# Early issue of the first four adaLN modulation rows ahead of the initial RMS norm, with the normalise/split hooks held back until the norm is done

A Trainium2 kernel in Tile, reviewed for correctness before it was run.

## The reference

~~~python
import math
import jax, jax.numpy as jnp
from jax import lax
import numpy as np
D_MODEL = 2048
BATCH = 1
SEQ = 256
DEPTH = 2
EPS = 1e-5
RWKV_HEAD = 64
RWKV_HEADS = D_MODEL // 2 // RWKV_HEAD
RWKV_DIM = RWKV_HEADS * RWKV_HEAD
DECAY_LORA = 64
ICLR_LORA = 64
GATE_LORA = 128
RWKV_LN_EPS = 64e-5
RWKV_PROJ = 3 * RWKV_DIM + DECAY_LORA + ICLR_LORA + GATE_LORA
RWKV_SPLITS = [RWKV_DIM, 2 * RWKV_DIM, 3 * RWKV_DIM, 3 * RWKV_DIM + DECAY_LORA,
               3 * RWKV_DIM + DECAY_LORA + ICLR_LORA]
GDN_HEAD = 128
GDN_HEADS = D_MODEL // 2 // GDN_HEAD
GDN_DIM = GDN_HEADS * GDN_HEAD
GDN_CONV = 4
GDN_CHUNK = 64
GDN_PROJ = 4 * GDN_DIM + 2 * GDN_HEADS
MIX_DIM = RWKV_DIM + GDN_DIM
PROJ_EVEN = RWKV_PROJ + GDN_PROJ
SSM_DINNER = 2 * D_MODEL
SSM_HEAD = 64
SSM_HEADS = SSM_DINNER // SSM_HEAD
SSM_GROUPS = 8
SSM_STATE = 128
SSM_CONV = 4
SSM_CHUNK = 128
SSM_CONV_DIM = SSM_DINNER + 2 * SSM_GROUPS * SSM_STATE
SSM_PROJ = SSM_DINNER + SSM_CONV_DIM + SSM_HEADS
FFN_HIDDEN = ((8 * D_MODEL + 767) // 768) * 256
kernel_name = "hybrid_rwkv7_gdn_mamba2_adaln"
def rms_norm(x, eps=EPS):
    xf = x.astype(jnp.float32)
    return (xf * lax.rsqrt(jnp.mean(xf * xf, -1, keepdims=True) + eps)).astype(x.dtype)
def l2_normalize(x, eps=1e-6):
    return x * lax.rsqrt(jnp.sum(x * x, -1, keepdims=True) + eps)
def ada_modulation(c, w, b):
    mod = (jax.nn.silu(c) @ w + b)[:, None, :]
    shift, scale, gate = jnp.split(mod, 3, axis=-1)
    return shift, scale, gate
def token_shift(p):
    return jnp.pad(p, ((0, 0), (1, 0), (0, 0)))[:, :-1]
def causal_conv1d(x, w, b=None):
    K, C = w.shape
    y = lax.conv_general_dilated(x, w.astype(x.dtype)[:, None, :], window_strides=(1,),
                                 padding=[(K - 1, 0)], dimension_numbers=('NWC', 'WIO', 'NWC'),
                                 feature_group_count=C)
    return y if b is None else y + b
def rwkv7_mix(p, mu, w0, w2, a0, a2, g2, k_k, k_a, r_k, ln_w, ln_b):
    p = p.astype(jnp.float32)
    B, T, _ = p.shape
    p = p + mu * (token_shift(p) - p)
    r, k, v, pw, pa, pg = jnp.split(p, RWKV_SPLITS, axis=-1)
    w = -jax.nn.softplus(-(w0 + jnp.tanh(pw) @ w2)) - 0.5
    a = jax.nn.sigmoid(a0 + pa @ a2)
    g = jax.nn.sigmoid(pg) @ g2
    heads = lambda t: t.reshape(B, T, RWKV_HEADS, RWKV_HEAD)
    kk = l2_normalize(heads(k * k_k), 1e-24)
    k = k * (1.0 + (a - 1.0) * k_a)
    r, k, v, a = heads(r), heads(k), heads(v), heads(a)
    decay = jnp.exp(-jnp.exp(heads(w)))
    b = kk * a
    def step(S, inp):
        r_t, d_t, k_t, v_t, kk_t, b_t = inp
        sa = jnp.einsum('bhvk,bhk->bhv', S, kk_t)
        S = S * d_t[:, :, None, :] - sa[..., None] * b_t[:, :, None, :] + v_t[..., None] * k_t[:, :, None, :]
        return S, jnp.einsum('bhvk,bhk->bhv', S, r_t)
    S0 = jnp.zeros((B, RWKV_HEADS, RWKV_HEAD, RWKV_HEAD), jnp.float32)
    xs = tuple(jnp.moveaxis(t, 1, 0) for t in (r, decay, k, v, kk, b))
    _, y = lax.scan(step, S0, xs)
    y = jnp.moveaxis(y, 0, 1)
    mean = jnp.mean(y, -1, keepdims=True)
    var = jnp.mean(jnp.square(y - mean), -1, keepdims=True)
    y = ((y - mean) * lax.rsqrt(var + RWKV_LN_EPS)).reshape(B, T, RWKV_DIM) * ln_w + ln_b
    y = y + (jnp.sum(r * k * r_k, -1, keepdims=True) * v).reshape(B, T, RWKV_DIM)
    return y * g
def chunk_gated_delta_rule(q, k, v, g, beta):
    B, T, H, Dk = q.shape
    Dv = v.shape[-1]
    C = GDN_CHUNK
    N = T // C
    def chunks(t):
        t = jnp.moveaxis(t, 2, 1)
        return t.reshape(B, H, N, C, *t.shape[3:])
    q, k, v, g, beta = map(chunks, (q, k, v, g, beta))
    gc = jnp.cumsum(g, axis=-1)
    causal = jnp.tril(jnp.ones((C, C), bool))
    strict = jnp.tril(jnp.ones((C, C), bool), -1)
    decay = jnp.exp(jnp.where(causal, gc[..., :, None] - gc[..., None, :], -jnp.inf))
    kb = k * beta[..., None]
    a_mat = jnp.where(strict, jnp.einsum('bhnck,bhnsk->bhncs', kb, k) * decay, 0.0)
    eye = jnp.eye(C, dtype=a_mat.dtype)
    rhs = jnp.concatenate([v * beta[..., None], kb * jnp.exp(gc)[..., None]], -1)
    sol = lax.linalg.triangular_solve(a_mat + eye, rhs, left_side=True, lower=True, unit_diagonal=True)
    u, w = sol[..., :Dv], sol[..., Dv:]
    qk = jnp.einsum('bhnck,bhnsk->bhncs', q, k) * decay
    qg = q * jnp.exp(gc)[..., None]
    g_last = gc[..., -1]
    kd = k * jnp.exp(g_last[..., None] - gc)[..., None]
    def step(S, inp):
        u_c, w_c, qk_c, qg_c, kd_c, gl_c = inp
        v_new = u_c - jnp.einsum('bhck,bhkv->bhcv', w_c, S)
        o_c = jnp.einsum('bhck,bhkv->bhcv', qg_c, S) + jnp.einsum('bhcs,bhsv->bhcv', qk_c, v_new)
        S = S * jnp.exp(gl_c)[..., None, None] + jnp.einsum('bhck,bhcv->bhkv', kd_c, v_new)
        return S, o_c
    xs = tuple(jnp.moveaxis(t, 2, 0) for t in (u, w, qk, qg, kd, g_last))
    S0 = jnp.zeros((B, H, Dk, Dv), jnp.float32)
    _, o = lax.scan(step, S0, xs)
    o = jnp.moveaxis(o, 0, 2).reshape(B, H, T, Dv)
    return jnp.moveaxis(o, 1, 2)
def gated_deltanet_mix(p, conv_w, a_log, dt_bias, norm_w):
    p = p.astype(jnp.float32)
    B, T, _ = p.shape
    qkv, z, pb, pa = jnp.split(p, [3 * GDN_DIM, 4 * GDN_DIM, 4 * GDN_DIM + GDN_HEADS], axis=-1)
    qkv = jax.nn.silu(causal_conv1d(qkv, conv_w))
    q, k, v = [t.reshape(B, T, GDN_HEADS, GDN_HEAD) for t in jnp.split(qkv, 3, axis=-1)]
    q = l2_normalize(q) * GDN_HEAD ** -0.5
    k = l2_normalize(k)
    beta = jax.nn.sigmoid(pb)
    g = -jnp.exp(a_log) * jax.nn.softplus(pa + dt_bias)
    o = chunk_gated_delta_rule(q, k, v, g, beta)
    o = rms_norm(o) * norm_w * jax.nn.silu(z.reshape(B, T, GDN_HEADS, GDN_HEAD))
    return o.reshape(B, T, GDN_DIM)
def ssd_chunked_scan(x, dt, A, bm, cm):
    B, T, H, P = x.shape
    G, S = bm.shape[2], bm.shape[3]
    Hg = H // G
    C = SSM_CHUNK
    N = T // C
    xdt = (x * dt[..., None]).reshape(B, N, C, G, Hg, P)
    a = (dt * A).reshape(B, N, C, G, Hg)
    bm = bm.reshape(B, N, C, G, S)
    cm = cm.reshape(B, N, C, G, S)
    causal = jnp.tril(jnp.ones((C, C), bool))[:, :, None, None]
    def step(state, inp):
        x_c, a_c, b_c, c_c = inp
        acum = jnp.cumsum(a_c, axis=1)
        L = jnp.exp(jnp.where(causal, acum[:, :, None] - acum[:, None, :], -jnp.inf))
        cb = jnp.einsum('blgn,bsgn->blsg', c_c, b_c)
        y = jnp.einsum('blsg,blsgh,bsghp->blghp', cb, L, x_c)
        y = y + jnp.einsum('blgn,bghpn->blghp', c_c, state) * jnp.exp(acum)[..., None]
        a_last = acum[:, -1]
        w_s = jnp.exp(a_last[:, None] - acum)
        state = state * jnp.exp(a_last)[..., None, None] + jnp.einsum('bsgn,bsgh,bsghp->bghpn', b_c, w_s, x_c)
        return state, y
    xs = tuple(jnp.moveaxis(t, 1, 0) for t in (xdt, a, bm, cm))
    state0 = jnp.zeros((B, G, Hg, P, S), jnp.float32)
    _, y = lax.scan(step, state0, xs)
    return jnp.moveaxis(y, 0, 1).reshape(B, T, H, P)
def mamba2_mix(h, w_in, conv_w, conv_b, dt_bias, a_log, d_skip, norm_w, w_out):
    B, T, _ = h.shape
    zxbcdt = (h @ w_in).astype(jnp.float32)
    z, xbc, dt = jnp.split(zxbcdt, [SSM_DINNER, SSM_DINNER + SSM_CONV_DIM], axis=-1)
    xbc = jax.nn.silu(causal_conv1d(xbc, conv_w, conv_b))
    xs, bm, cm = jnp.split(xbc, [SSM_DINNER, SSM_DINNER + SSM_GROUPS * SSM_STATE], axis=-1)
    xs = xs.reshape(B, T, SSM_HEADS, SSM_HEAD)
    bm = bm.reshape(B, T, SSM_GROUPS, SSM_STATE)
    cm = cm.reshape(B, T, SSM_GROUPS, SSM_STATE)
    dt = jax.nn.softplus(dt + dt_bias)
    y = ssd_chunked_scan(xs, dt, -jnp.exp(a_log), bm, cm)
    y = y + xs * d_skip[:, None]
    y = (y.reshape(B, T, SSM_DINNER) * jax.nn.silu(z)).reshape(B, T, SSM_GROUPS, SSM_DINNER // SSM_GROUPS)
    y = rms_norm(y).reshape(B, T, SSM_DINNER) * norm_w
    return y.astype(h.dtype) @ w_out
def swiglu(h, w1, w3, w2):
    return (jax.nn.silu(h @ w1) * (h @ w3)) @ w2
def setup_inputs(seed: int = 0) -> dict:
    key = jax.random.key(seed)
    ks = iter(jax.random.split(key, 64))
    nrm = lambda shape, s: jax.random.normal(next(ks), shape, jnp.float32) * s
    uni = lambda shape, lo, hi: jax.random.uniform(next(ks), shape, jnp.float32, lo, hi)
    NE = (DEPTH + 1) // 2
    NO = DEPTH // 2
    def dt_bias(shape):
        dt = jnp.exp(uni(shape, math.log(1e-3), math.log(1e-1)))
        return dt + jnp.log(-jnp.expm1(-dt))
    return {
        "x": nrm((BATCH, SEQ, D_MODEL), 1.0),
        "c": nrm((BATCH, D_MODEL), 1.0),
        "ada_mix_w": nrm((DEPTH, D_MODEL, 3 * D_MODEL), 0.5 * D_MODEL ** -0.5),
        "ada_mix_b": nrm((DEPTH, 3 * D_MODEL), 0.02),
        "ada_ffn_w": nrm((DEPTH, D_MODEL, 3 * D_MODEL), 0.5 * D_MODEL ** -0.5),
        "ada_ffn_b": nrm((DEPTH, 3 * D_MODEL), 0.02),
        "hg_w_in": nrm((NE, D_MODEL, PROJ_EVEN), D_MODEL ** -0.5),
        "hg_w_out": nrm((NE, MIX_DIM, D_MODEL), MIX_DIM ** -0.5),
        "rwkv_mu": uni((NE, RWKV_PROJ), 0.0, 1.0),
        "rwkv_w0": uni((NE, RWKV_DIM), -6.0, -0.5),
        "rwkv_w2": nrm((NE, DECAY_LORA, RWKV_DIM), 0.5 * DECAY_LORA ** -0.5),
        "rwkv_a0": nrm((NE, RWKV_DIM), 0.1),
        "rwkv_a2": nrm((NE, ICLR_LORA, RWKV_DIM), ICLR_LORA ** -0.5),
        "rwkv_g2": nrm((NE, GATE_LORA, RWKV_DIM), GATE_LORA ** -0.5),
        "rwkv_k_k": 0.85 + nrm((NE, RWKV_DIM), 0.02),
        "rwkv_k_a": 1.0 + nrm((NE, RWKV_DIM), 0.02),
        "rwkv_r_k": nrm((NE, RWKV_HEADS, RWKV_HEAD), 0.1),
        "rwkv_ln_w": 1.0 + nrm((NE, RWKV_DIM), 0.02),
        "rwkv_ln_b": nrm((NE, RWKV_DIM), 0.02),
        "gdn_conv_w": nrm((NE, GDN_CONV, 3 * GDN_DIM), GDN_CONV ** -0.5),
        "gdn_a_log": jnp.log(uni((NE, GDN_HEADS), 1.0, 16.0)),
        "gdn_dt_bias": dt_bias((NE, GDN_HEADS)),
        "gdn_norm_w": 1.0 + nrm((NE, GDN_HEAD), 0.02),
        "ssm_w_in": nrm((NO, D_MODEL, SSM_PROJ), D_MODEL ** -0.5),
        "ssm_conv_w": nrm((NO, SSM_CONV, SSM_CONV_DIM), SSM_CONV ** -0.5),
        "ssm_conv_b": nrm((NO, SSM_CONV_DIM), 0.02),
        "ssm_dt_bias": dt_bias((NO, SSM_HEADS)),
        "ssm_a_log": jnp.log(uni((NO, SSM_HEADS), 1.0, 16.0)),
        "ssm_d": 1.0 + nrm((NO, SSM_HEADS), 0.02),
        "ssm_norm_w": 1.0 + nrm((NO, SSM_DINNER), 0.02),
        "ssm_w_out": nrm((NO, SSM_DINNER, D_MODEL), SSM_DINNER ** -0.5),
        "ffn_w1": nrm((DEPTH, D_MODEL, FFN_HIDDEN), D_MODEL ** -0.5),
        "ffn_w3": nrm((DEPTH, D_MODEL, FFN_HIDDEN), D_MODEL ** -0.5),
        "ffn_w2": nrm((DEPTH, FFN_HIDDEN, D_MODEL), FFN_HIDDEN ** -0.5),
        "final_norm_w": 1.0 + nrm((D_MODEL,), 0.02),
    }
def reference(x, c, ada_mix_w, ada_mix_b, ada_ffn_w, ada_ffn_b, hg_w_in, hg_w_out,
              rwkv_mu, rwkv_w0, rwkv_w2, rwkv_a0, rwkv_a2, rwkv_g2, rwkv_k_k, rwkv_k_a,
              rwkv_r_k, rwkv_ln_w, rwkv_ln_b, gdn_conv_w, gdn_a_log, gdn_dt_bias, gdn_norm_w,
              ssm_w_in, ssm_conv_w, ssm_conv_b, ssm_dt_bias, ssm_a_log, ssm_d, ssm_norm_w,
              ssm_w_out, ffn_w1, ffn_w3, ffn_w2, final_norm_w):
    for i in range(DEPTH):
        j = i // 2
        shift, scale, gate = ada_modulation(c, ada_mix_w[i], ada_mix_b[i])
        h = rms_norm(x) * (1.0 + scale) + shift
        if i % 2 == 0:
            p = h @ hg_w_in[j]
            y_a = rwkv7_mix(p[..., :RWKV_PROJ], rwkv_mu[j], rwkv_w0[j], rwkv_w2[j], rwkv_a0[j],
                            rwkv_a2[j], rwkv_g2[j], rwkv_k_k[j], rwkv_k_a[j], rwkv_r_k[j],
                            rwkv_ln_w[j], rwkv_ln_b[j])
            y_b = gated_deltanet_mix(p[..., RWKV_PROJ:], gdn_conv_w[j], gdn_a_log[j],
                                     gdn_dt_bias[j], gdn_norm_w[j])
            y = jnp.concatenate([y_a, y_b], axis=-1).astype(x.dtype) @ hg_w_out[j]
        else:
            y = mamba2_mix(h, ssm_w_in[j], ssm_conv_w[j], ssm_conv_b[j], ssm_dt_bias[j],
                           ssm_a_log[j], ssm_d[j], ssm_norm_w[j], ssm_w_out[j])
        x = x + gate * y
        shift, scale, gate = ada_modulation(c, ada_ffn_w[i], ada_ffn_b[i])
        h = rms_norm(x) * (1.0 + scale) + shift
        x = x + gate * swiglu(h, ffn_w1[i], ffn_w3[i], ffn_w2[i])
    return rms_norm(x) * final_norm_w
_first_inputs = setup_inputs
def setup_inputs(seed=0):
    import zlib
    import numpy as np
    out = dict(_first_inputs(seed))
    spreads = {}
    factors = {'rwkv_w2': 8.0,
     'rwkv_a0': 8.0,
     'rwkv_k_k': 8.0,
     'rwkv_k_a': 8.0,
     'rwkv_ln_w': 8.0,
     'rwkv_ln_b': 8.0,
     'gdn_a_log': 4.443,
     'gdn_norm_w': 8.0,
     'ssm_conv_b': 7.712,
     'ssm_d': 8.0,
     'ssm_norm_w': 8.0,
     'final_norm_w': 2.873}
    for name, (base, spread) in spreads.items():
        noise = np.random.default_rng([zlib.crc32(name.encode()), seed]).standard_normal(out[name].shape)
        drawn = base * np.exp(spread * noise) if base else spread * noise
        out[name] = __import__('jax').numpy.asarray(drawn.astype(out[name].dtype))
    for name, factor in factors.items():
        out[name] = (out[name] * factor).astype(out[name].dtype)
    return out
_narrow_inputs = setup_inputs
def setup_inputs(seed=0):
    out = dict(_narrow_inputs(seed))
    wider = {'ada_ffn_b': 4.32,
     'rwkv_k_k': 6.2,
     'rwkv_ln_w': 4.14,
     'rwkv_ln_b': 3.93,
     'gdn_a_log': 12.0,
     'gdn_dt_bias': 10.46,
     'gdn_norm_w': 5.87,
     'ssm_d': 4.22,
     'ssm_norm_w': 3.84,
     'final_norm_w': 3.3}
    for name, times in wider.items():
        mean = out[name].mean()
        out[name] = (mean + times * (out[name] - mean)).astype(out[name].dtype)
    return out
_drawn_inputs = setup_inputs
def setup_inputs(seed=0):
    import zlib
    import numpy as np
    out = dict(_drawn_inputs(seed))
    spreads = {}
    factors = {}
    for name, (base, spread) in spreads.items():
        noise = np.random.default_rng([zlib.crc32(name.encode()), seed]).standard_normal(out[name].shape)
        drawn = base * np.exp(spread * noise) if base else spread * noise
        out[name] = __import__('jax').numpy.asarray(drawn.astype(out[name].dtype))
    for name, factor in factors.items():
        out[name] = (out[name] * factor).astype(out[name].dtype)
    return out
~~~

## The kernel before

This version passed the check below.

Parts that the change does not touch are left out, as marked.

~~~python
import math
from contextlib import ExitStack
import numpy as np
import concourse.bass as bass
import concourse.tile as tile
from concourse import mybir
from concourse._compat import with_exitstack
F32 = mybir.dt.float32
F32R = mybir.dt.float32r
AF = mybir.ActivationFunctionType
ALU = mybir.AluOpType
AX = mybir.AxisListType
PSUM = bass.MemoryType.PSUM
DRAM = bass.MemoryType.DRAM
P = 128
T = 256
KT = 16
NH = 44
NHH = 22
EPS = 1e-5
KAPPA = -0.5 * math.exp(-0.5)
_COLS = [
# ... lines 23 to 26 left out
COL = {}
# ... lines 28 to 31 left out
NPRM = _n
_ROWS = [("gal", 8), ("gdt", 8), ("sal", 64), ("sdt", 64)]
ROW = {}
# ... lines 35 to 38 left out
NROW = _n
_CST = [("ident", 128), ("tri", 128), ("gmask", 256), ("lvl8", 64), ("lvl16", 64), ("blk2", 64), ("ones", 64)]
CST = {}
# ... lines 42 to 45 left out
NCST = _n
ORDER0 = [(q[0], int(q[1:])) for q in "r0 r1 z0 g0 r2 r3 g1 r4 z1 r5 g2 r6 r7 g3 z2 z3".split()]
LATENCY = 4.0
_AT = {q: i + (0.5 if q[0] == "z" else LATENCY) for i, q in enumerate(k + str(j) for k, j in ORDER0)}
YORDER0 = sorted(range(KT), key=lambda q: _AT[f"r{q}"] if q < 8 else max(_AT[f"g{q // 2 - 4}"], _AT[f"z{q // 2 - 4}"]))
CUTS = [0, 9, 12, 16]
FIRST0 = "gates v0 la lg r0 k0 r1 k1 v1 V0 Q0 K0 z0 z1".split()
def _names0():
    out = list(FIRST0)
    for k, j in ORDER0:
# ... lines 56 to 59 left out
        else:
            q = [f"z{2 * j}", f"z{2 * j + 1}"]
        out += [z for z in q if z not in out]
    return out
NAMES0 = _names0()
KE = 14
KM = 8
SLAB0, SLAB1, SLABF = len(FIRST0), 7, 8
STEP = 1
LAG = 4
SOON = 1000.0
INI = 6
RAW = 5
PIECE = 8
LEAD = 2
PARTS = 3
WORK0 = 6
WORK1 = 10
IDLE = 500.0
ADAS = 2
FILL = -500.0
LATE = 2000.0
DUE = 1.0
QUEUE = 0.0
EARLY = 48
PADS = 3
BURST = (3,)
SPARE = 3
FLIGHT = 4
INVERSES = 4
AHEAD = -600.0
BACKLOG = 4000.0
# ... lines 92 to 140 left out
def prepare(i):
# ... lines 142 to 155 left out
    ], 1)
    d["rows"] = np.concatenate([
        i["gdn_a_log"][0], i["gdn_dt_bias"][0], i["ssm_a_log"][0], i["ssm_dt_bias"][0]])[None, :]
    d["cst"] = _constants()
# ... lines 160 to 209 left out
class Clock:
# ... lines 211 to 231 left out
    def keys(self, x):
        b = getattr(x, "bass_ap", None)
        if b is None:
            return []
        q = b.tensor
        name = self.alias.get(q.name, q.name)
        ap = list(b.ap)
        if not name.startswith(("h", "y", "x", "t", "g", "R", "M")) or len(ap) < 2:
            return [name]
        f = 1
        for k in list(q.shape)[1:]:
            f *= k
        o = b.offset % f
        e = o + sum((k - 1) * st for st, k in ap[1:])
        return [(name, z) for z in range(o // 256, e // 256 + 1)]
    def cost(self, i, name):
# ... lines 248 to 260 left out
        if e == t.DVE:
            ps = any(getattr(getattr(x, "bass_ap", None), "tensor", None) is not None
                     and x.bass_ap.tensor.name.startswith("bank") for x in list(i.outs) + list(i.ins))
            if name in ("tensor_scalar", "tensor_copy") and not ps:
                return 65.0 + 0.53 * n
            return (130.0 if name == "scalar_tensor_tensor" else 70.0) + 1.05 * n
# ... lines 267 to 271 left out
    def issue(self, i, name):
# ... lines 273 to 275 left out
        for x in i.ins:
            for k in self.keys(x):
                w = self.wr.get(k)
                if w is not None:
                    t = max(t, w[0] + self.lag(w[1], e))
        for x in i.outs:
            for k in self.keys(x):
                for d in (self.wr, self.rd):
                    w = d.get(k)
                    if w is not None:
                        t = max(t, w[0] + self.lag(w[1], e))
        if dma:
# ... lines 288 to 302 left out
class Ordered:
# ... lines 304 to 306 left out
    def __getattr__(self, name):
        f = getattr(self._eng, name)
        def call(*a, **k):
            n = len(self._tc.nc.cur_bb.bb.instructions)
            r = f(*a, **k)
            for i in self._tc.nc.cur_bb.bb.instructions[n:]:
                p = self._last.get(i.engine)
                if p is not None:
                    self._tc.add_manual_dep(
# ... lines 316 to 322 left out
class Chain:
    def __init__(self, gen, after):
        self.gen, self.after = gen, after
        self.ready, self.done, self.wait, self.running = 0.0, False, None, False
@with_exitstack
def trunk(ctx: ExitStack, tc: tile.TileContext, I, out):
    nc = tc.nc
    clock = Clock()
    V, S, G, PE, SP = (Ordered(tc, e, clock) for e in (nc.vector, nc.scalar, nc.gpsimd, nc.tensor, nc.sync))
    pool = lambda name, bufs=1, **k: ctx.enter_context(tc.tile_pool(name=name, bufs=bufs, **k))
# ... lines 333 to 339 left out
    ET = mybir.EngineType
# ... lines 341 to 351 left out
    banks = [pp_.tile([P, 512], F32, name=f"bank{q}") for q in range(8)]
# ... lines 353 to 355 left out
    mine = [[]]
    def bank(keep=False, spare=SPARE):
        if keep and len(mine) == 1:
            force(lambda: len(busy) < 8 - spare)
        q = min((q for q in range(8) if q not in busy),
                key=lambda q: clock.since(bname[q]))
        busy.add(q)
        if not keep:
            mine[-1].append(q)
        return banks[q]
    def release(*ts):
        for t in ts:
            if isinstance(t, list):
# ... lines 369 to 371 left out
                t = t[0]
            busy.discard(next(q for q in range(8) if banks[q] is t))
    def step(c):
        mine.append([])
# ... lines 376 to 379 left out
        except StopIteration:
            c.done = True
            chains.remove(c)
        c.running = False
        c.ready = max(clock.mark, c.ready)
        clock.mark = m
        busy.difference_update(mine.pop())
    def blocked(c):
        return c.running or any(not a.done for a in c.after) or (c.wait is not None and not c.wait())
    def run():
        again = True
        while again:
            again = False
            pe = clock.at(ET.PE)
            for c in list(chains):
# ... lines 395 to 406 left out
    def force(stop):
        while not stop():
            c = min((c for c in chains if not blocked(c)), key=lambda c: c.ready)
            fill_ada(c.ready - IDLE)
            step(c)
    def drain():
        force(lambda: not chains)
    x_in = tc.tile_pool(name="xin", bufs=1, side="right", reuse_waits="tile")
    x0 = x_in.__enter__().tile([P, KT, T], F32, name="xin")
    cst = cp.tile([P, NCST], F32, name="cst")
    prm = cp.tile([P, NPRM], F32, name="prm")
    rows = cp.tile([P, NROW], F32, name="rows")
    silc = cp.tile([P, 2048], F32, name="silc")
    SP.dma_start(silc, I["crow"].to_broadcast([P, 2048]))
    S.dma_start(x0, I["xT"])
    S.dma_start(cst, I["cst"])
    S.dma_start(prm, I["prm"])
    S.activation(silc, silc, AF.Silu)
    hhi = cp.tile([P, KT, T], F32R, name="hhi")
    hlo = cp.tile([P, KT, T], F32R, name="hlo")
    h2 = (hhi, hlo)
    def K(name, n=None):
        w = dict(_CST)[name] if n is None else n
        return cst[:, CST[name]:CST[name] + w]
    zeros = cp.tile([P, 1], F32R, name="zeros")
    S.activation(zeros, cst[:, CST["blk2"] + 2:CST["blk2"] + 3], AF.Copy)
    ident, tri = K("ident"), K("tri")
    ones1 = K("ones", 64)
    gmask = cst[:, CST["tri"]:CST["tri"] + 384]
    def prc(name, j=0, n=1):
        return prm[:, COL[name] + j:COL[name] + j + n]
    def rowc(name):
        o = ROW[name]
        return rows[:, o:o + dict(_ROWS)[name]]
    half_neg = cp.tile([P, 4], F32, name="half_neg")
    G.memset(half_neg, -0.5)
    half_pos = cp.tile([P, 4], F32, name="half_pos")
    G.memset(half_pos, 0.5)
    mod = cp.tile([P, 4, 48], F32, name="mod")
    seq, adaq = [], []
    def pieces(phase):
        r, o = [], 0
        for n in sizes(phase):
            r.append(("w", I[phase][o:o + n * P * P].rearrange("(p f) -> p f", p=P), n))
            o += n * P * P
        return r
    def plan(w, adas):
        a = [r + (e,) for r in adas for e in range(2)]
        adaq.extend(r + (len(seq) + int(DUE * i * len(w) / len(a)),) for i, r in enumerate(a))
        seq.extend(w)
    ada_of = lambda l, qs: [(l, q, n) for q in qs for n in range(16)]
    w0, wf1 = pieces("in0"), pieces("ffn1")
    for n in range(KT + 1):
        if n < KT:
            seq.extend(("a", 0, r, n) for r in (1, 0))
        if n > 0:
            seq.extend(w0.pop(0) for _ in halves(SLAB0))
    plan(w0 + pieces("out0"), ada_of(0, (2,)) + ada_of(1, (1, 0)))
    plan(pieces("ffn0"), ada_of(1, (2,)) + ada_of(2, (1, 0, 2)))
    plan(pieces("in1") + pieces("out1"), ada_of(3, (1, 0)))
    plan(wf1[:88], ada_of(3, (2,)))
    plan(wf1[88:], [])
    rawt = [wp.tile([P, 1024], F32, name=f"raw{q}") for q in range(RAW)]
    rname = [name_of(t) for t in rawt]
    rfree = list(range(RAW))
    ini = ExitStack()
    inip = ini.enter_context(tc.tile_pool(name="ini", bufs=1, reuse_waits="tile"))
    init = [inip.tile([P, 2, 1024], F32, name=f"ini{q}") for q in range(INI)]
    iname = [name_of(t) for t in init]
    ifree = list(range(INI))
    st = {"raw": 0, "item": 0, "off": 0}
    lows = []
    raws, parts, known, sums = {}, [], set(), {}
    after_ada = {}
    adat = [wp.tile([P, 1024], F32, name=f"adat{q}") for q in range(ADAS)]
    aname = [name_of(t) for t in adat]
    adas = []
    def load_ada(t, l, r, n, e):
        SP.dma_start(t, I["ada"][l, 16 * r + n, e])
    def issue_raw(upto=-1):
        while st["raw"] < len(seq):
            it = seq[st["raw"]]
            free, names = (rfree, rname) if it[0] == "w" else (ifree, iname)
            if not free:
                return
            q = min(free, key=lambda q: clock.since(names[q]))
            if st["raw"] > upto and clock.since(names[q]) > clock.at(ET.PE) + QUEUE:
                return
            free.remove(q)
            if it[0] == "w":
                SP.dma_start(rawt[q][:, :it[2] * P], it[1])
            else:
                l, r, n = it[1:]
                SP.dma_start(init[q], I["ada"][l, 16 * r + n].rearrange("e p f -> p e f"))
            raws[st["raw"]] = q
            st["raw"] += 1
    def free_raw(q):
        rfree.append(q)
        issue_raw()
    def issue_ada():
        while adaq and len(adas) < ADAS and adaq[0][4] <= st["item"] + EARLY:
            q = next(q for q in range(ADAS) if q not in [a[0] for a in adas])
            if adas and clock.since(aname[q]) > clock.at(ET.PE) + QUEUE:
                return
            adas.append((q,) + adaq.pop(0))
            load_ada(adat[q], *adas[-1][1:5])
    def ada_half(t, l, r, n, e):
        if e == 0:
            sums[l, r, n] = cp.tile([P, 1], F32, tag="adap", name=nm("adap"), bufs=6)
        pt = sums[l, r, n]
        o = mod[:, l, 16 * r + n:16 * r + n + 1] if e else pt
        V.tensor_tensor_reduce(t, t, silc[:, 1024 * e:1024 * (e + 1)], 1.0,
                               pt if e else prc("adab", 48 * l + 16 * r + n), ALU.mult, ALU.add, o)
        if e:
            if r == 1:
                V.tensor_scalar(o, o, 1.0, None, ALU.add)
            known.add((l, r, n))
    def fill_ada(until=None):
        issue_ada()
        while adas:
            q, l, r, n, e, due = adas[0]
            v = clock.at(ET.DVE)
            if until is None:
                until = clock.at(ET.PE) + (LATE if due <= st["item"] else FILL)
            if v > until or clock.since(aname[q]) > until:
                return
            take_ada()
    def take_ada():
        q = adas.pop(0)
        ada_half(adat[q[0]], *q[1:5])
        issue_ada()
    def modc(l, r, n):
        while (l, r, n) not in known:
            if not adas:
                q = adaq[0][:4] + (0,)
                adaq[0] = q
                issue_ada()
            take_ada()
        return mod[:, l, 16 * r + n:16 * r + n + 1]
    def split_next():
        while st["item"] < len(seq):
            i = st["item"]
            issue_raw(i)
            force(lambda: st["raw"] > i)
            it, q = seq[i], raws[i]
            if it[0] == "a":
                raws.pop(i)
                st["item"] += 1
                l, r, n = it[1:]
                t = init[q].rearrange("p e f -> p (e f)")
                o = mod[:, l, 16 * r + n:16 * r + n + 1]
                V.tensor_tensor_reduce(t, t, silc, 1.0, prc("adab", 48 * l + 16 * r + n), ALU.mult, ALU.add, o)
                if r == 1:
                    V.tensor_scalar(o, o, 1.0, None, ALU.add)
                known.add((l, r, n))
                ifree.append(q)
                issue_raw()
                hook(it[1:4])
                if not after_ada:
                    hook()
                continue
            n = min(PIECE, it[2] - st["off"])
            if 0 < it[2] - st["off"] - n < PIECE // 2:
                n = (it[2] - st["off"] + 1) // 2
            a, b = st["off"] * P, (st["off"] + n) * P
            hi = wp.tile([P, PIECE * P], F32R, tag="whi", name=nm("whi"), bufs=PARTS)
            lo = wp.tile([P, PIECE * P], F32R, tag="wlo", name=nm("wlo"), bufs=PARTS)
            S.activation(hi[:, :b - a], rawt[q][:, a:b], AF.Copy)
            parts.append((hi, lo, n))
            st["off"] += n
            end = st["off"] == it[2]
            if end:
                st["off"] = 0
                st["item"] += 1
                raws.pop(i)
            lows.append((hi, lo, a, b, q, end))
            return
    def low_parts():
        while lows:
            hi, lo, a, b, q, end = lows.pop(0)
            V.tensor_tensor(lo[:, :b - a], rawt[q][:, a:b], hi[:, :b - a].bitcast(F32), ALU.subtract)
            if end:
                free_raw(q)
    hooks = []
    def hook(row=None):
        while hooks:
            hooks.pop(0)()
        if row in after_ada:
            hooks.append(after_ada.pop(row))
    def prefetch():
        while len(parts) < PARTS - 1 and st["item"] < len(seq):
            split_next()
    def lin_tile(ps, act, kts, first=True, last=True):
        lin_tiles([ps], act, kts, [first], [last])
    def lin_tiles(pss, act, kts, first, last):
        kts = list(kts)
        units = [(ps, kt, f and kt == kts[0], z and kt == kts[-1])
                 for ps, f, z in zip(pss, first, last) for kt in kts]
        while units:
            hi, lo, n = next_piece()
            m = len(kts) if any(first) and len(pss) > 1 else n
            for i in range(0, n, m):
                products(units[i:i + m], hi, lo, i, act)
            del units[:n]
    def next_piece():
        if not parts:
            split_next()
        low_parts()
        piece = parts.pop(0)
        while len(parts) < PARTS - 2 and st["item"] < len(seq):
            split_next()
        return piece
    def products(units, hi, lo, o, act):
        ahi, alo = act
        n = len(units)
        lag = min(LAG, n)
        w = lambda t, i: t[:, (o + i) * P:(o + i + 1) * P]
        for i in range(n + lag):
            if i < n:
                ps, kt, a, z = units[i]
                PE.matmul(ps, w(hi, i), ahi[:, kt, :], start=a, stop=False)
                PE.matmul(ps, w(hi, i), alo[:, kt, :], start=False, stop=False)
            if i >= lag:
                ps, kt, a, z = units[i - lag]
                PE.matmul(ps, w(lo, i - lag), ahi[:, kt, :], start=False, stop=z)
            if i % STEP == STEP - 1 or i == n + lag - 1:
                low_parts()
                issue_raw()
                run()
                if max(clock.at(ET.DVE), clock.at(ET.Activation)) < clock.at(ET.PE) + SOON:
                    prefetch()
                fill_ada()
    def clear(b):
        PE.matmul(b, zeros.to_broadcast([P, P]), zeros.to_broadcast([P, 512]), start=True, stop=False)
    def lin_slab(ps, act, ahead):
        last = {name_of(p): i for i, p in enumerate(ps)}
        for q in last:
            clear(banks[bname.index(q)])
        n = LEAD + 1
        for kt in range(KT):
            for k in range(n + 1) if kt == 0 else (kt + n,):
                for i, q in enumerate((k, k - 1)):
                    if 0 <= q < KT:
                        ahead(q, i)
            units = [(p, kt, False, kt == KT - 1 and last[name_of(p)] == i) for i, p in enumerate(ps)]
            while units:
                hi, lo, w = next_piece()
                products(units[:w], hi, lo, 0, act)
                del units[:w]
    def split(hi, lo, src):
        S.activation(hi, src, AF.Copy)
        V.tensor_tensor(lo, src, hi.bitcast(F32), ALU.subtract)
    def rpow(o, ps, n, scale, eps, expo=half_neg):
        t = mp.tile([P, 4], F32, tag="rpow", name=nm("rpow"), bufs=4)
# ... lines 661 to 666 left out
    def sum_sq(sq):
        if "a" not in sqa:
            sqa["a"] = cp.tile([P, T], F32, tag="sqacc", name=nm("sqacc"), bufs=1)
# ... lines 670 to 672 left out
    def rstd_x():
# ... lines 674 to 677 left out
        r = cp.tile([P, 2], F32, tag="rstd", name=nm("rstd"), bufs=2)
# ... lines 679 to 683 left out
    def scaled(l, t, x, kt):
        S.activation(t[:, kt, :], x[:, kt, :], AF.Copy, scale=modc(l, 1, kt))
    def shifted(l, u, kt, stage):
        sh = modc(l, 0, kt)
        if stage == 0:
            S.activation(hhi[:, kt, :], u, AF.Identity, bias=sh)
        else:
            V.scalar_tensor_tensor(hlo[:, kt, :], u, sh, hhi[:, kt, :].bitcast(F32), ALU.add, ALU.subtract)
    def norm_mod(l, t):
        rb = rstd_x()
        t = xt[t]
        def ahead(kt, stage):
# ... lines 696 to 699 left out
            shifted(l, t[:, kt, :], kt, stage)
            if stage and kt == KT - 1:
                release(rb)
        return ahead
    def out_tiles(l, m, ps, x, nxt=None):
        ms = range(m, m + len(ps))
        for o, m in zip(ps, ms):
            V.scalar_tensor_tensor(x[:, m, :], o, modc(l, 2, m), x[:, m, :], ALU.mult, ALU.add)
        if nxt is None:
            return
        last = nxt[0] == 4
# ... lines 711 to 713 left out
        sq = [mp.tile([P, T], F32, tag="sq", name=nm("sq"), bufs=1) if last else nxt[1][:, m, :] for m in ms]
# ... lines 715 to 722 left out
    def ffn(l, x, told, tnew):
# ... lines 724 to 727 left out
        with tc.tile_pool(name=f"ffn{l}", bufs=1, reuse_waits="tile") as fp:
            ghi = fp.tile([P, NHH, T], F32R, name=f"ghi{l}")
            glo = fp.tile([P, NHH, T], F32R, name=f"glo{l}")
            for half in range(2):
                for jj in range(NHH):
# ... lines 733 to 738 left out
                    s = fp.tile([P, T], F32, tag="fs", name=nm("fs"), bufs=2)
                    g = fp.tile([P, T], F32, tag="fg", name=nm("fg"), bufs=2)
# ... lines 741 to 751 left out
    class Claim:
# ... lines 753 to 760 left out
        def put(self, *vs):
            for v in vs:
                i = next(i for i, o in enumerate(self.owner) if o[0] is v)
                self.free.append(self.owner.pop(i)[1])
        def end(self):
# ... lines 766 to 772 left out
    def fill(pool, mx, name, shape, n, zero=None):
        pool.clear()
        for q in range(n):
            pool.append(mx.tile(shape, F32, name=f"{name}{q}"))
            if zero is not None:
                G.memset(zero(pool[-1]), 0.0)
    MS = P * P + P
    zheld = {8: [], 16: []}
    class Slot:
        def __init__(self, q, mx):
            self.big = mx.tile([P, 4 * T + 2 * 258], F32, name=f"Big{q}")
            self.a = mx.tile([P, 512], F32, name=f"Ra{q}")
            self.b = mx.tile([P, 512], F32, name=f"Rb{q}")
            self.sm = [mx.tile([P, 12], F32, name=f"sm{q}_{i}") for i in range(4)]
    class Inverse:
        def __init__(self, q, ip):
            self.q = slice(64 * (q % 2), 64 * (q % 2) + 64)
            self.scrA = dr.tile([4 * MS], F32, name=f"scrA{q}")
            self.scrU = dr.tile([4 * MS], F32, name=f"scrU{q}")
            self.nAT = ip.tile([P, 512], F32, name=f"nAT{q}")
            self.U = ip.tile([P, 512], F32, name=f"U{q}")
            self.Tm = ip.tile([P, 512], F32, name=f"Tm{q}")
# ... lines 795 to 801 left out
    def tri_inverse(zt, sl):
# ... lines 803 to 806 left out
        L, W, X = U[sl.q, 64:128], U[sl.q, 0:64], Tm[sl.q, 0:64]
# ... lines 808 to 827 left out
        for b in (8, 16):
# ... lines 829 to 831 left out
            z = zt[b]
            yield lambda: not zheld[b]
            zheld[b].append(1)
            ps = bank()
# ... lines 836 to 890 left out
    def conv_silu(rel, items):
        pads = yield from take(pfree, len(items))
        ws = yield from claim(len(items))
        tl = []
        for (o, src, w, bias), c in zip(items, pads):
            y = ws.get()
            S.activation(c[:, 3:], src, AF.Copy)
            if bias is None:
                S.activation(y, src, AF.Copy, scale=w[3])
            else:
                S.activation(y, src, AF.Identity, scale=w[3], bias=bias)
            tl.append((o, w, c, y))
        release(*rel)
# ... lines 904 to 929 left out
    def open_x(name):
        xg[name] = tc.tile_pool(name=name, bufs=1, side="right", reuse_waits="tile")
        x = xg[name].__enter__().tile([P, KT, T], F32, name=name)
# ... lines 933 to 936 left out
    def layer0(pss):
        with tc.tile_pool(name="y0", bufs=1, reuse_waits="tile") as yp:
            ymix = yp.tile([P, KT, T], F32, name="ymix0")
            part = yp.tile([P, KE - KM, T], F32, name="part0")
            c = CUTS[-2]
            with tc.tile_pool(name="mi0", bufs=1, reuse_waits="tile") as ip, \
                    tc.tile_pool(name="mx0", bufs=1, reuse_waits="tile") as mx:
# ... lines 944 to 952 left out
                drain()
            x = open_x("x0")
            load_x = lambda m: SP.dma_start(x[:, m:m + 4, :], I["xT"][:, m:m + 4, :])
            for m in (0, KM):
                load_x(m)
            t = open_x("t0")
            partial(c, KT, ymix, chain_of, pss)
            for m in (4, KM + 4):
# ... lines 961 to 973 left out
    def half(b, i):
        return b[:, i * T:(i + 1) * T]
    def both(ps, kts, first, last):
        if len(kts) <= 4:
            lin_tiles([half(ps, i) for i in range(2)], h2, kts, [first] * 2, last)
        else:
            for i in range(2):
                lin_tile(half(ps, i), h2, kts, first, last[i])
    def partial(a, b, ymix, chain_of, pss):
        force(lambda: all(c.done for q in YORDER0[a:b] for c in chain_of[q]))
        for kt in range(a, b):
            split(hhi[:, kt, :], hlo[:, kt, :], ymix[:, YORDER0[kt], :])
        for m in range(KM // 2):
            if a == 0:
                pss.append(bank(True))
                clear(pss[-1])
            both(pss[m], range(a, b), False, [False, b == KT])
    def mixer0(ymix, mx, ip, pss):
        zt = {b: ip.tile([P, 512], F32, name=f"z{b}") for b in (8, 16)}
# ... lines 993 to 1010 left out
        pre = mx.tile([P, 26 + 16 + 8], F32, name="pre0")
# ... lines 1012 to 1016 left out
        oka = mx.tile([P, 8], F32, name="oka")
# ... lines 1018 to 1039 left out
        la = mx.tile([P, T], F32, name="la")
        lg = mx.tile([P, T], F32, name="lg")
# ... lines 1042 to 1100 left out
    def rwkv_pair(j, src, rel, la, lg, lora, hp, mx, ip, zt, ymix):
# ... lines 1102 to 1113 left out
        th3 = n2(thw)
        S.activation(th3[:, :, 1:], n2(pa[:, 0:T]), AF.Tanh, scale=0.5, bias=hw0[:, jc])
        S.activation(ta, pa[:, T:2 * T], AF.Tanh, scale=0.5, bias=ha0[:, jc])
        V.tensor_scalar(th3[:, :, 1:], th3[:, :, 1:], 1.0, None, ALU.add)
        for n in range(2):
# ... lines 1119 to 1122 left out
        c3, cc3 = n2(c), n2(cc)
        V.tensor_tensor(cc3, c3, c3[:, :, 64:65].to_broadcast([P, 2, 129]), ALU.subtract)
        f = sl.sm[0][:, 0:2]
        V.tensor_tensor(f[:, 0:1], cc[:, 128:129], c[:, 129 + 64:129 + 65], ALU.add)
# ... lines 1127 to 1136 left out
        AQ = sl.a
# ... lines 1138 to 1143 left out
        yield
        S.activation(ta, ta, AF.Identity, scale=hka[:, jc], bias=oka[:, jc])
        rk = ta
        V.tensor_tensor(rk, k, ta, ALU.mult)
# ... lines 1148 to 1170 left out
        GM = sl.big[:, 0:1536].rearrange("p (m c) -> p m c", m=4)
# ... lines 1172 to 1184 left out
        U = iv.U
        RS, y = nAT[:, 0:T], nAT[:, T:2 * T]
        bv, g2, S0 = iv.Tm[:, 0:T], iv.Tm[:, T:T + P], iv.Tm[:, T + P:2 * T]
        R, SA = RS[:, 0:P], RS[:, P:T]
# ... lines 1189 to 1193 left out
        for n in range(2):
            ns = slice(n * P, (n + 1) * P)
            pr = bank()[:, 0:P]
            if n == 1:
                mm(pr, AQ4[:, 1, 0, :], S0, True, False)
            for h in range(2):
                hs = slice(64 * h, 64 * h + 64)
# ... lines 1201 to 1213 left out
            if n == 0:
                pst = bank()[:, 0:P]
                mm(pst, tok[:, 384:512], tok[:, 0:P], True, False)
                mm(pst, tok[:, 256:384], SA, False, True)
                for h in range(2):
                    hs = slice(64 * h, 64 * h + 64)
                    S.activation(S0[hs, hs], pst[hs, hs], AF.Copy, scale=f[hs, 1:2])
            py = ps_y[:, ns]
            if n == 1:
                mm(py, AQ4[:, 1, 1, :], S0, True, False)
            for h in range(2):
                m = 2 * n + h
                o = lambda c: py[c, 64 * h:64 * h + 64]
                ts = slice(n * P + 64 * h, n * P + 64 * h + 64)
                mm2(o, GM[:, m, 2 * P:3 * P], tok[:, ts], n == 0, False)
                mm2(o, GM[:, m, 0:P], SA[:, 64 * h:64 * h + 64], False, n == 0 or h == 1)
            if n == 0:
                yield
# ... lines 1232 to 1239 left out
        yield
        V.tensor_tensor(h4(yc), h4(y), st_[:, 0:4].unsqueeze(2).to_broadcast([P, 4, 64]), ALU.subtract)
        S.activation(ysq, yc, AF.Square)
        V.tensor_reduce(st_[:, 4:8], h4(ysq), AX.X, ALU.add)
# ... lines 1244 to 1251 left out
        yf = RS
        S.activation(yf, ps_o[:, 0:T], AF.Identity, scale=prc("lnw", j), bias=prc("lnb", j))
        V.tensor_tensor(yf, yf, ps_o[:, T:2 * T], ALU.add)
        pg = bank()
# ... lines 1256 to 1259 left out
    def gdn_gates(mx, src, rel, g0):
        t = lambda s, n=16: mx.tile([P, n], F32, name="gg" + s)
# ... lines 1262 to 1284 left out
        scr = dr.tile([16, P], F32, name="gscr")
# ... lines 1286 to 1293 left out
        wse = t("wse", 8)
        V.tensor_tensor(wse, lastr, gcc[:, 0:8], ALU.subtract)
        S.activation(wse, wse, AF.Exp)
        g0["g"] = beta, gcc, egc, negc, wse, scr
# ... lines 1298 to 1302 left out
    def gdn_pair(j, own, g0, mx, ip, zt, ymix):
# ... lines 1304 to 1310 left out
        for i in range(2):
# ... lines 1312 to 1314 left out
            E = half(iv.Tm, i)
# ... lines 1316 to 1322 left out
            for n in range(2):
                S.activation(E[:, n * P:(n + 1) * P], E[:, n * P:(n + 1) * P], AF.Relu, scale=-1.0,
                             bias=gcc[:, 8 * n + h:8 * n + h + 1])
            S.activation(E, E, AF.Exp, scale=-1.0)
            V.tensor_tensor(n2(E), n2(E), tri.unsqueeze(1).to_broadcast([P, 2, P]), ALU.mult)
# ... lines 1328 to 1366 left out
        U = iv.U
# ... lines 1368 to 1445 left out
    def layer1(x, told):
# ... lines 1447 to 1450 left out
        with tc.tile_pool(name="y1", bufs=1, reuse_waits="tile") as yp:
            ymix = yp.tile([P, 32, T], F32, name="ymix1")
            with tc.tile_pool(name="mx1", bufs=1, reuse_waits="tile") as mx:
                mixer1(ymix, mx, pss)
                for kt in range(KT):
                    split(hhi[:, kt, :], hlo[:, kt, :], ymix[:, kt, :])
                for m in range(16):
                    ps = bank(True)
# ... lines 1459 to 1463 left out
            with tc.tile_pool(name="yo1", bufs=1, reuse_waits="tile") as fp:
                yhi = fp.tile([P, KT, T], F32R, name="yhi1")
                ylo = fp.tile([P, KT, T], F32R, name="ylo1")
# ... lines 1467 to 1473 left out
    def mixer1(ymix, mx, pss):
        fill(wfree, mx, "w", [P, 260], WORK1)
        fill(pfree, mx, "pad", [P, T + 3], PADS, lambda q: q[:, 0:3])
        t1 = lambda s, n: mx.tile([P, n], F32, name="s1" + s)
        pre = [t1(s, n) for s, n in (("hdt", 128), ("ac", 128), ("wsd", 64))]
        scr = dr.tile([P, P], F32, name="sscr")
        prev = spawn(ssd_steps(pss.pop(0), pre, scr))
        t = lambda s, n=T, b=1, tag=None: mx.tile([P, n], F32, tag="m" + (tag or s), name=nm("m" + s), bufs=b)
# ... lines 1482 to 1548 left out
    def ssd_steps(pr, pre, scr):
# ... lines 1550 to 1565 left out
        V.tensor_copy(ac, ps2[:, 0:128])
        V.tensor_tensor(wsd, ps2[:, 128:192], ac[:, 0:64], ALU.subtract)
        S.activation(wsd, wsd, AF.Exp)
        yield
# ... lines 1570 to 1575 left out
    def ssd_group(g, bT, cT, xs, pre, t, ymix, zs):
# ... lines 1577 to 1579 left out
        M = t("ar", 2048, 1)
# ... lines 1581 to 1606 left out
        V.scalar_tensor_tensor(n2(cbm), n2(ps[:, 0:T]), 0.25, tri.unsqueeze(1).to_broadcast([P, 2, P]),
                               ALU.mult, ALU.mult)
        btok = t("btok", P)
        S.activation(btok, ps[:, 256:384], AF.Copy, scale=0.5)
        for n in range(2):
            for h in range(8):
                q = n * 8 + h
                S.activation(M[:, q * P:(q + 1) * P], M[:, q * P:(q + 1) * P], AF.Relu, scale=-1.0,
                             bias=ac[:, 64 * n + 8 * g + h:64 * n + 8 * g + h + 1])
            yield
        G.tensor_tensor(h8(ce), h8(ce), cT[:, P:T].unsqueeze(1).to_broadcast([P, 8, P]), ALU.mult)
        yield
        pst = bank()
        mm(pst, btok, xw, True, True)
        state = t("state", 512, 1)
        S.activation(state, pst, AF.Copy, scale=0.5)
        yield
        for n in range(2):
            ns = slice(n * 1024, (n + 1) * 1024)
            S.activation(M[:, ns], M[:, ns], AF.Exp, scale=-1.0)
            Mn = h8(M[:, ns])
            V.tensor_tensor(Mn, Mn, cbm[:, n * P:(n + 1) * P].unsqueeze(1).to_broadcast([P, 8, P]),
                            ALU.mult)
            yield
        yield lambda: len(zs) > g and all(c.done for c in zs[g])
        sd2 = t("sd2", 4, 2)
        V.tensor_scalar(sd2, prc("sd", 4 * g, 4), 0.5, None, ALU.mult)
        for i2 in range(2):
            psy = bank(True)
            for i in range(2):
                for n in range(2):
                    for e in range(2):
                        h = 4 * i2 + 2 * i + e
                        q = n * 8 + h
                        o = psy[64 * e:64 * e + 64, i * T + n * P:i * T + (n + 1) * P]
                        xd = xdt[:, n * 512 + h * 64:n * 512 + (h + 1) * 64]
                        mm(o, xd, M[:, q * P:(q + 1) * P], True, n == 0)
                    if n == 1:
                        for e in range(2):
                            h = 4 * i2 + 2 * i + e
                            o = psy[64 * e:64 * e + 64, i * T + P:i * T + 2 * P]
                            mm(o, state[:, h * 64:(h + 1) * 64], ce[:, h * P:(h + 1) * P], False, True)
                if i == 0:
                    yield
            for i in range(2):
                q = 2 * i2 + i
                o, y = xs[:, q * T:(q + 1) * T], ymix[:, 4 * g + q, :]
                V.scalar_tensor_tensor(o, o, sd2[:, q:q + 1], psy[:, i * T:(i + 1) * T], ALU.mult, ALU.add)
                V.tensor_tensor(y, y, o, ALU.mult)
            release(psy)
            yield
    t0 = open_x("tin")
    pq = bank(True)
    for kt in range(KT):
        S.activation(t0[:, kt, :], x0[:, kt, :], AF.Square)
    for n in range(2):
        for kt in range(KT):
            mm(pq[:, 64 * n:64 * n + 64], t0[:, kt, n * P:(n + 1) * P], ones1, kt == 0, kt == KT - 1)
    r0 = cp.tile([P, 2], F32, tag="rstd", name=nm("rstd"), bufs=2)
    rpow(r0, pq[:, 0:128:64], 2, 1.0 / 2048, EPS)
    release(pq)
    pq = bank(True)
    bcast_tok(pq, r0)
    rb0 = inip.tile([P, T], F32, name="rb0")
    S.activation(rb0, pq[:, 0:T], AF.Copy)
    release(pq)
    S.dma_start(rows, I["rows"].to_broadcast([P, NROW]))
    for kt in range(KT):
        G.tensor_tensor(x0[:, kt, :], x0[:, kt, :], rb0, ALU.mult)
    def first(kt):
        def f():
            u = t0[:, kt, :]
            S.activation(u, x0[:, kt, :], AF.Identity, scale=modc(0, 1, kt), bias=modc(0, 0, kt))
            S.activation(hhi[:, kt, :], u, AF.Copy)
            G.tensor_tensor(hlo[:, kt, :], u, hhi[:, kt, :].bitcast(F32), ALU.subtract)
        return f
    for kt in range(KT):
        after_ada[(0, 0, kt)] = first(kt)
    pss, pre_ = [bank(True, 1) for q in range(SLAB0 // 2)], {}
    for i, q in enumerate(FIRST0):
        if i % 2 == 0:
            share = [pss[i // 2], 2]
        pre_[q] = (pss[i // 2][:, i % 2 * T:(i % 2 + 1) * T], share)
    lin_slab([pre_[q][0] for q in FIRST0], h2, lambda kt, stage: None)
    ini.close()
    close_x("tin")
    x_in.__exit__(None, None, None)
    x = layer0(pre_)
    ffn(1, x, "t0", "t0b")
    layer1(x, "t0b")
    ffn(3, x, "t1", None)
    rb = rstd_x()
    for q in range(4):
        o = x[:, 4 * q:4 * q + 4, :]
        V.tensor_tensor(o, o, rb[:, 0:T].unsqueeze(1).to_broadcast([P, 4, T]), ALU.mult)
        SP.dma_start(out[:, 4 * q:4 * q + 4, :], o)
    close_x("x0")
def kernel(**inputs):
    import concourse.bacc as bacc
    from concourse.bass_utils import run_bass_kernel_spmd
    d = prepare(inputs)
    nc = bacc.Bacc("TRN2", target_bir_lowering=False, num_devices=1)
    aps = {k: nc.dram_tensor("in_" + k, v.shape, F32, kind="ExternalInput").ap() for k, v in d.items()}
    out = nc.dram_tensor("out_0", (P, KT, T), F32, kind="ExternalOutput").ap()
    with tile.TileContext(nc) as tc:
        trunk(tc, aps, out)
    r = run_bass_kernel_spmd(nc, [{"in_" + k: v for k, v in d.items()}], core_ids=[0])
    y = r.results[0]["out_0"]
    return np.ascontiguousarray(y.transpose(1, 0, 2).reshape(2048, T).T)[None]
~~~

## The change

The first adaLN modulation rows depend only on `c` and the ada weights, not on the norm of `x`. The change therefore reduces four of them on the Vector engine before the sum of squares, the rstd and the broadcast are emitted, by means of a row budget in `split_next`. The callbacks that scale, shift and split `x0` into `hhi`/`hlo` need the normalised `x0`, so a `hold` flag keeps them queued until the multiplication by `rb0` has been emitted. After that the slab of first projections should run as before, with its first rows already available.

~~~diff
--- before.py
+++ after.py
@@ -473,9 +473,9 @@
     inip = ini.enter_context(tc.tile_pool(name="ini", bufs=1, reuse_waits="tile"))
     init = [inip.tile([P, 2, 1024], F32, name=f"ini{q}") for q in range(INI)]
     iname = [name_of(t) for t in init]
     ifree = list(range(INI))
-    st = {"raw": 0, "item": 0, "off": 0}
+    st = {"raw": 0, "item": 0, "off": 0, "hold": True}
     lows = []
     raws, parts, known, sums = {}, [], set(), {}
     after_ada = {}
     adat = [wp.tile([P, 1024], F32, name=f"adat{q}") for q in range(ADAS)]
@@ -542,10 +542,14 @@
                 adaq[0] = q
                 issue_ada()
             take_ada()
         return mod[:, l, 16 * r + n:16 * r + n + 1]
-    def split_next():
+    def split_next(rows=None):
         while st["item"] < len(seq):
+            if rows is not None:
+                rows -= 1
+                if rows < 0:
+                    return
             i = st["item"]
             issue_raw(i)
             force(lambda: st["raw"] > i)
             it, q = seq[i], raws[i]
@@ -588,9 +592,9 @@
             if end:
                 free_raw(q)
     hooks = []
     def hook(row=None):
-        while hooks:
+        while hooks and not st["hold"]:
             hooks.pop(0)()
         if row in after_ada:
             hooks.append(after_ada.pop(row))
     def prefetch():
@@ -1655,8 +1659,18 @@
                 V.tensor_tensor(y, y, o, ALU.mult)
             release(psy)
             yield
     t0 = open_x("tin")
+    def first(kt):
+        def f():
+            u = t0[:, kt, :]
+            S.activation(u, x0[:, kt, :], AF.Identity, scale=modc(0, 1, kt), bias=modc(0, 0, kt))
+            S.activation(hhi[:, kt, :], u, AF.Copy)
+            G.tensor_tensor(hlo[:, kt, :], u, hhi[:, kt, :].bitcast(F32), ALU.subtract)
+        return f
+    for kt in range(KT):
+        after_ada[(0, 0, kt)] = first(kt)
+    split_next(4)
     pq = bank(True)
     for kt in range(KT):
         S.activation(t0[:, kt, :], x0[:, kt, :], AF.Square)
     for n in range(2):
@@ -1672,17 +1686,9 @@
     release(pq)
     S.dma_start(rows, I["rows"].to_broadcast([P, NROW]))
     for kt in range(KT):
         G.tensor_tensor(x0[:, kt, :], x0[:, kt, :], rb0, ALU.mult)
-    def first(kt):
-        def f():
-            u = t0[:, kt, :]
-            S.activation(u, x0[:, kt, :], AF.Identity, scale=modc(0, 1, kt), bias=modc(0, 0, kt))
-            S.activation(hhi[:, kt, :], u, AF.Copy)
-            G.tensor_tensor(hlo[:, kt, :], u, hhi[:, kt, :].bitcast(F32), ALU.subtract)
-        return f
-    for kt in range(KT):
-        after_ada[(0, 0, kt)] = first(kt)
+    st["hold"] = False
     pss, pre_ = [bank(True, 1) for q in range(SLAB0 // 2)], {}
     for i, q in enumerate(FIRST0):
         if i % 2 == 0:
             share = [pss[i // 2], 2]
~~~

## The check

The check is the build for the chip, then a run in the instruction-level simulator with its race detector on. The run must end, and the outputs must be finite and agree with the reference within bounds. The ways it can end:

A. it passes
B. a data race: two accesses to the same memory (SBUF, PSUM or DRAM) that nothing orders, a PSUM bank conflict among them
C. a semaphore race: a wait that different increments can meet, or an increment or clear that is not ordered with a wait and can change what the wait sees
D. deadlock or hang: instructions wait on each other for ever, whether the build finds the cycle, the simulator stops, or the run times out
E. NaN or inf turns up in an output or on the way
F. wrong values: finite, but they differ from the reference by more than the check allows
G. a read of memory that was never written or still holds another tile's data, or an access out of bounds
H. the build refuses the kernel: no space, an operand or instruction that the hardware rules do not allow, or a check of the builder such as low-precision accumulation
I. the chip stops the program with an error

## The review, before the run

**Row budget.** `seq` starts with `a(1,0) a(0,0)` for n=0. For n=1 it has `a(1,1) a(0,1)`, then the weight items for kt=0, then `a(1,2) a(0,2)`, and so on. `split_next(4)` counts 4→3→2→1→0 and returns when the count goes negative. It consumes exactly items 0 to 3 and splits no weight item. Each of these rows has a free `ini` buffer (`INI = 6`), and `issue_raw(i)` makes `st["raw"] > i`. `force` therefore never takes `min` over an empty chain list. Safe.

**Operands of the early rows.** `silc` has been through Silu, `prm` has been loaded, and `mod` is written per column. All are ordinary Tile dependencies. The parameter `rows` only shadows the tile of that name. `t0` is opened before the closures are built. Safe.

**PSUM.** `pq` is taken and released as before. Seven banks are kept with `spare=1`, so the seventh request sees 6 < 7. `clear` opens each bank with `start=True`, and the slab adds with `start=False`. Unchanged.

**Hooks: the doubtful place.** `hhi[:, kt, :]` and `hlo[:, kt, :]` are first written by `first(kt)`, which runs only from `hook`. `hook` is called only while an `"a"` item is being processed.

Before the change:
- `a(0,0)` queues `first(0)`.
- `a(1,1)` runs it, still ahead of the kt=0 weights.
- `a(0,1)` queues `first(1)`.
- `a(1,2)` runs that, ahead of the kt=1 weights.

After the change, items 0 to 3 go by with `st["hold"]` True:
- Item 1 queues `first(0)`.
- Item 2 calls `hook`, but `while hooks and not st["hold"]` blocks it.
- Item 3 queues `first(1)`.

Then `st["hold"] = False` is set, and nothing flushes the queue. No `hook()` call follows, and neither the bank requests nor the building of `pre_` reaches one.

`lin_slab` then starts with a no-op `ahead`. At kt=0 `next_piece` finds `parts` empty and calls `split_next()`, which starts at item 4. That is a weight item, so it splits and returns without reaching `hook`. The top-up `while len(parts) < PARTS - 2` (fewer than 1) takes one more piece. `SLAB0` is 14 blocks and a raw tile holds 1024/128 = 8, so kt=0 has at least two weight items. The second piece is item 5, again without a hook.

`products` then emits, at i=0, `PE.matmul(ps, w(hi, i), ahi[:, kt, :], start=a, stop=False)` and its `alo` twin with kt=0. At this point in program order nothing has written `hhi` or `hlo`; both are fresh `cp` tiles. The earliest rescue is `prefetch()` after that pair. It can reach item 6, `a(1,2)`, and run `first(0)` and `first(1)`. That is too late for unit 0, the `gates` column. If the `SOON` test declines, all seven units of the piece read unwritten operands.

Tile cannot repair this. It derives dependencies from program order, so the matmul has no writer to wait for, and the later activation becomes a write after a read. The slot of `hhi` is also assigned at its first write, which now comes after its first read. If the read reaches the simulator, it is of memory that was never written. As "PSUM — Partial Sum Buffer" in the Trainium skill describes, later matmuls only add to the bank, so a wrong product would stay in the sum.

For kt ≥ 1 the order holds: `first(1)` runs at item 6, before items 8 and 9. Only kt=0 is exposed.

**Other risks.** Every engine access still goes through Tile, so an unordered race or a semaphore fault is unlikely. A scheduler stall over the unallocated tile, or NaN being the first thing reported, are the main alternatives. No numerics changed.

Least trust: the gap between `st["hold"] = False` and the first matmul of `lin_slab`.

A 0.06, B 0.02, C 0.01, D 0.08, E 0.17, F 0.05, G 0.57, H 0.03, I 0.01

Forecast: G

## The result

The version read memory that it had not written, or went out of bounds.

~~~text
RuntimeError: Attempt to read data for sbuf tensor hhi_90 (id: 11) accessed memory that's uninitialized
~~~

## The repair

A later version passed the same check. Against the failing version:

~~~diff
--- before.py
+++ after.py
@@ -1654,21 +1654,25 @@
                     yield
             for i in range(2):
                 q = 2 * i2 + i
                 o, y = xs[:, q * T:(q + 1) * T], ymix[:, 4 * g + q, :]
                 V.scalar_tensor_tensor(o, o, sd2[:, q:q + 1], psy[:, i * T:(i + 1) * T], ALU.mult, ALU.add)
                 V.tensor_tensor(y, y, o, ALU.mult)
             release(psy)
             yield
     t0 = open_x("tin")
+    def normed(kt):
+        G.tensor_tensor(x0[:, kt, :], x0[:, kt, :], rb0, ALU.mult)
     def first(kt):
         def f():
             u = t0[:, kt, :]
+            if kt + 3 < KT:
+                normed(kt + 3)
             S.activation(u, x0[:, kt, :], AF.Identity, scale=modc(0, 1, kt), bias=modc(0, 0, kt))
             S.activation(hhi[:, kt, :], u, AF.Copy)
             G.tensor_tensor(hlo[:, kt, :], u, hhi[:, kt, :].bitcast(F32), ALU.subtract)
         return f
     for kt in range(KT):
         after_ada[(0, 0, kt)] = first(kt)
     split_next(4)
     pq = bank(True)
     for kt in range(KT):
@@ -1679,21 +1683,22 @@
     r0 = cp.tile([P, 2], F32, tag="rstd", name=nm("rstd"), bufs=2)
     rpow(r0, pq[:, 0:128:64], 2, 1.0 / 2048, EPS)
     release(pq)
     pq = bank(True)
     bcast_tok(pq, r0)
     rb0 = inip.tile([P, T], F32, name="rb0")
     S.activation(rb0, pq[:, 0:T], AF.Copy)
     release(pq)
     S.dma_start(rows, I["rows"].to_broadcast([P, NROW]))
-    for kt in range(KT):
-        G.tensor_tensor(x0[:, kt, :], x0[:, kt, :], rb0, ALU.mult)
+    for kt in range(3):
+        normed(kt)
     st["hold"] = False
+    hook()
     pss, pre_ = [bank(True, 1) for q in range(SLAB0 // 2)], {}
     for i, q in enumerate(FIRST0):
         if i % 2 == 0:
             share = [pss[i // 2], 2]
         pre_[q] = (pss[i // 2][:, i % 2 * T:(i % 2 + 1) * T], share)
     lin_slab([pre_[q][0] for q in FIRST0], h2, lambda kt, stage: None)
     ini.close()
     close_x("tin")
     x_in.__exit__(None, None, None)
~~~

## Which parts matter

Each of these was run through the same check:

- only the part of the repair at lines 1663 to 1663 (from `def first(kt):`) of the failing version: read memory that it had not written, or went out of bounds, as before
- the repair without its part at lines 1666 to 1666 (from `S.activation(u, x0[:, kt, :], AF.Identity, scale=modc(0, 1, kt), bias=`) of the failing version: gave wrong values ("output 0 (1, 256, 2048): relative error 2.636e-02 (under 2e-2 is asked for); farthest at (0, 82, 1967): -4.996631622314453 for -3.9737250804901123")
- the repair without its part at lines 1688 to 1691 (from `for kt in range(KT):`) of the failing version: read memory that it had not written, or went out of bounds, as before

## Why

**The fault.** `hhi` and `hlo` for the first slab are written only by the closures that `first(kt)` returns. In the code shown, those closures run only from `hook`, and `hook` is called only from `split_next` while it handles an `"a"` item.

The change added two conditions. `split_next(4)` consumes the first four items of `seq` early, and `while hooks and not st["hold"]:` keeps the queue shut meanwhile.

The four items are ada rows (1,0), (0,0), (1,1) and (0,1), where the first number is `r`:
- (0,0) queues `first(0)`.
- (1,1) would have run it before the change, but `st["hold"]` is True.
- (0,1) queues `first(1)`.

After the norm, `st["hold"] = False` opens the gate, but it runs nothing. The next `hook` call needs another `"a"` item, and the next items in `seq` are the kt = 0 weights. There are at least two of them, because `SLAB0` is 14 blocks and a raw tile holds 1024 / 128 = 8.

`lin_slab` then calls `next_piece`. That call splits one weight item and tops up with one more, so it reaches no `"a"` item. `products` emits `PE.matmul(ps, w(hi, i), ahi[:, kt, :], start=a, stop=False)` with kt = 0. No earlier instruction in program order writes `hhi`, so the matmul has no writer to wait for. The simulator reports the read of `hhi_90` as uninitialised. `hhi` is the operand of the first of the two matmuls, which fits its being named rather than `hlo`.

**The repair.** The cure is `hook()` directly after `st["hold"] = False`. It runs `first(0)` and `first(1)` after the norm and before `lin_slab`. Row (1,2) then finds the queue empty, (0,2) queues `first(2)`, and (1,3) runs that ahead of the kt = 2 weights, as before the change. This supplies the missing data; it does not merely silence the check, since the full repair also passes the value check.

The runs of parts agree:
- Adding only `normed` leaves the fault.
- Leaving out the part that holds `hook()` and the shortened loop leaves the fault.
- Keeping that part but leaving out the `normed(kt + 3)` call in `f` removes the uninitialised read and gives wrong values instead.

That last failure belongs to the repair's second change. With `for kt in range(3):`, only slices 0 to 2 of `x0` are multiplied by `rb0` up front, so `first(0)` to `first(12)` must multiply slices 3 to 15. Without the call, 13 of the 16 slices go unnormalised. The relative error is only 2.636e-02, plausibly because `x` is drawn with unit variance over 2048 columns, so the rstd is close to 1.

`normed` and the shortened loop have nothing to do with the uninitialised read. They move GpSimd work later and must go together. By the code, `hook()` alone with the full loop kept should cure the read (not run).

**Not settled.** No run isolates `hook()` from the shortened loop. How many matmuls after the first also read unwritten data is open: it depends on when `prefetch` reaches row (1,2), and `halves` is left out.

## On a chip

Yes, by the code: the first matmul on `hhi[:, 0, :]` comes before any write in program order, so nothing makes it wait for that data and it would multiply whatever bytes lay in SBUF. The Trainium skill's "PSUM — Partial Sum Buffer" says that a matmul without the first-matmul flag adds where the status bit is set, so that product would stay in the projection's sum and give wrong numbers without an error. No chip run is shown.

## The review in hindsight

The review was right on cause and letter. The deciding step was: "Then `st["hold"] = False` is set, and nothing flushes the queue." It followed the budgeted items that touch the queue one by one, then checked that `next_piece` with its top-up stays inside the kt = 0 weights, and so found the first matmul ahead of the first write.

Some details went beyond the code shown: "all seven units of the piece" and the numbers for item 6 and items 8 and 9 assume that `halves(SLAB0)` gives exactly two items of seven, and `halves` is left out. The conclusion needed only "at least two weight items", which the review did derive from the width of a raw tile.

It also kept open a scheduler stall over the tile's slot. The run shows that the build went through and the read reached the simulator.

## What to carry to other kernels

When a change puts a gate in front of a queue of deferred writes, find the call that drains the queue after the gate opens and check that it precedes the first reader in program order; clearing a flag drains nothing. When items are consumed ahead of time, list which callbacks each item used to trigger and see where they now run. When work moves from one loop into callbacks, check that the two together cover every index once: here missing 13 of the 16 slices gave a relative error of only 2.636e-02, not far over the bound of 2e-2.
